# Two transformer layers with stick-breaking, sparse and memory attention and gated MLP

A Trainium2 kernel in raw Bass, and a series of changes to it. Each change is traced through the code, then its result is given.

SP streams weight pieces into a ring of four `raw` buffers; ACT rounds each piece to `hi`, DVE subtracts to get `lo`, and PE accumulates three products per tile into PSUM banks. `PLAN` is a static schedule that attaches further steps of each engine to the ticks of this stream, and counting semaphores order the engines. After each output projection, ACT squares the banks into `ss` while DVE multiplies them by a gain row into `y`. The row sums give `rpost`, and the scaled `y` is added to the residual `x` in four column blocks for each of two token tiles. For the last norm, `last_tile` finishes one token tile at a time, and SP sends each block of `x` to `out` when `x_new` reaches its count.

## The inputs

The reference program's inputs, by name, type and shape:

~~~text
x: float32 [1, 256, 2048]
mem: float32 [1, 256, 2048]
positions: int32 [1, 256]
norm_g: float32 [2, 5, 2048]
w_in_sb: float32 [1, 2048, 5120]
w_in_nsa: float32 [1, 2048, 3620]
cmp_pe: float32 [1, 2, 32, 128]
cmp_w1: float32 [1, 2, 4096, 256]
cmp_w2: float32 [1, 2, 256, 128]
w_mem_kv: float32 [2, 2048, 1024]
w_o: float32 [2, 2048, 2048]
w_ffn_gate: float32 [2, 2048, 5632]
w_ffn_up: float32 [2, 2048, 5632]
ffn_conv_w: float32 [2, 3, 5632]
ffn_conv_b: float32 [2, 5632]
w_ffn_down: float32 [2, 5632, 2048]
~~~

## The kernel

This version passes the check below. Parts that the changes do not touch are left out, as marked.

~~~python
import itertools
from contextlib import ExitStack
import numpy as np
import concourse.bass as bass
from concourse import mybir
F32 = mybir.dt.float32
F32R = mybir.dt.float32r
BF16 = mybir.dt.bfloat16
I32 = mybir.dt.int32
ACT = mybir.ActivationFunctionType
ALU = mybir.AluOpType
AX_X = mybir.AxisListType.X
P = 128
T = 256
D = 2048
DT = D // P
DFF = 5632
FT = DFF // P
W = 512
HEADS, MEM_HEADS, GROUPS = 12, 4, 2
HPG = HEADS // GROUPS
CMP_STRIDE, CMP_LEN = 16, 32
NC = T // CMP_STRIDE - 1
SCALE = P ** -0.5
EPS = 1e-6
NEG = -1e30
GUARD = -1e29
RING = 4
LEAD = 3
PAIRS = DFF // W
MAGIC = 1.5 * 2.0 ** 23
TWO_PI_PARTS = (6.28125, 1.93500518798828125e-3, 3.01991598e-7)
C_IDENT, C_NEGL, C_NEGONES, C_FREQ = 0, P, 2 * P, 3 * P
C_SEL = 3 * P + P // 2
C_ONES, C_EPS, C_HALFPI = (C_SEL + 2 * NC + k for k in (0, 2, 3))
C_PERM = C_SEL + 2 * NC + 4
C_COLS = C_PERM + 2 * P
M_IDENT, M_STICK, M_CAUSAL, M_CMP = 0, P, 2 * P, 3 * P
M_COLS = 3 * P + 2 * CMP_STRIDE
BY_BLOCKS = ["mem0k", "qm0"] + [f"{n}{i}" for i in range(3) for n in "qk"]
class Chunk:
    def __init__(self, name, w, ci, x, banks, kts=range(0, DT, 2), kind="wide", gate=None):
        self.name, self.w, self.ci, self.x, self.banks = name, w, ci, x, banks
        self.kts, self.kind, self.gate = list(kts), kind, gate
        self.ticks = []
    @property
    def last(self):
        return self.ticks[-1]
class Plan:
    def __init__(self):
        self.pieces, self.chunks = [], {}
        self.steps = {e: {} for e in ("pe", "act", "dve", "pool", "sp")}
        self.staged, self.direct = [], []
    def chunk(self, *a, **k):
        c = Chunk(*a, **k)
        self.chunks[c.name] = c
        return c
    def put(self, c, p):
        c.ticks.append(len(self.pieces))
        self.pieces.append((c, p))
    def run(self, c):
        for p in range(len(c.kts)):
            self.put(c, p)
    def at(self, name, p=-1, off=0):
        return self.chunks[name].ticks[p] + off
    def do(self, tick, step, *args, on):
        for e in on.split():
            self.steps[e].setdefault(tick, []).append((step, args))
# ... lines 69 to 137 left out
    def keep(name, dest, scale="h"):
        k = len(s.direct)
        s.direct.append((name, dest, scale))
        do(at(name), "keep", k, on="act")
    def post(k, names, feeds):
        last = at(names[3])
        for c, n in enumerate(names if k == 1 else names[:3]):
            do(at(n), "ychunk", k, c, on="act dve")
        do(at(names[3], 1), "warm", k, on="act")
        do(at(names[0], 5), "gain_row", k, on="sp")
        if not feeds:
            for t in range(2):
                do(last, "last_tile", t, on="act dve")
            return
        if k == 1:
            do(last, "post", k, on="act dve")
        else:
            do(last - 3, "tile", k, 0, on="act dve")
            do(last, "tile", k, 1, on="act dve")
        late = [0, 0, 1, 2]
        for c in range(4):
            if c:
                do(last + late[c], "xscale", k, c, on="act")
            if c or k == 1:
                do(last + late[c], "xadd", k, c, on="dve")
            if c == 0 and k % 2 == 0:
                do(last, "keep_busy", 16, on="pe")
            for j in (2 * c, 2 * c + 1):
                do(last + feeds[j], "turnx", k + 1, j, on="pe act dve")
        for c in range(4):
            do(last + feeds[7] - 3 + c, "xsq", k + 1, c, on="act")
        do(last + feeds[7] + 1, "rx", k + 1, on="act dve")
        if k % 2 == 0:
            do(last + feeds[7] + 3, "rxturn", k + 1, on="pe dve")
# ... lines 172 to 208 left out
        def evacuate(name, tick):
            k = len(s.staged)
            s.staged.append((name, None, "ffn", 0, "p"))
            do(tick, "evac", k, on="act")
# ... lines 213 to 276 left out
PLAN = schedule()
def build(nc, A):
    with ExitStack() as ctx:
        def sb(name, shape, dt=F32, stack=ctx):
            return stack.enter_context(nc.sbuf_tensor(name, shape, dt))
        def sem(name):
            return ctx.enter_context(nc.semaphore(name))
        views = itertools.count()
        def region(tensors):
            v = next(views)
            with ExitStack() as over:
                return [sb(f"{n}_{v}", s, dt, over) for n, s, dt in tensors]
# ... lines 289 to 299 left out
        vcmp, hs, ehid, eg, hidp = region([
            ("vcmp", [P, GROUPS, P], F32), ("hs", [P, 2, 2, 2 * NC], F32), ("ehid", [P, 3, 4 * NC], F32),
            ("eg", [P, 2, 3 * HEADS], F32), ("hidp", [P, T], F32)])
        mem_d, = region([("mem_d", [P, 4, T], F32)])
        cv = sb("cv", [P, 2, W])
        mf = sb("mf", [P, 2, W])
        cst = sb("cst", [P, C_COLS])
        msk = sb("msk", [P, M_COLS], BF16)
        gains = sb("gains", [P, 2, 3, DT])
        ss, xs = sb("ss", [P, 2, 4]), sb("xs", [P, 2, 4])
        tot, xtot, root, rpost, rx, rxp, rmem, nrx = (sb(n, [P, 2]) for n in (
            "tot", "xtot", "root", "rpost", "rx", "rxp", "rmem", "nrx"))
        mxs, nb, sums, guard, rs, wgt = (sb(n, [P, 8]) for n in ("mxs", "nb", "sums", "guard", "rs", "wgt"))
        neg = sb("neg", [P, 2 * P], F32R)
        pos, posf = sb("pos", [P, 2], I32), sb("posf", [P, 2])
        sb("line", [P, 88])
        mid, = region([("mid", [P, FT, 2, T], F32R)])
        _, taps = region([("mid_front", [P, FT - 4, 2, T], F32R), ("taps", [P, 4, W], F32)])
        o, q4, k4 = region([("o", [P, DT, 2, T], F32R), ("q4", [P, 2, 4, T], F32), ("k4", [P, 2, 4, T], F32)])
        _, _, kT, kc, vc = region([
            ("o_a", [P, DT, 2, T], F32R), ("q4_a", [P, 2, 4, T], F32), ("kT", [P, GROUPS, 2, T + 16], F32),
            ("kc", [P, GROUPS, T], F32), ("vc", [P, GROUPS, T], F32)])
        blk0, blk1, blkf0, blkf1, gt = region([
            ("blk0", [P, CMP_LEN, 4 * NC], F32R), ("blk1", [P, CMP_LEN, 4 * NC], F32R),
            ("blkf0", [P, CMP_LEN, 2 * NC], F32), ("blkf1", [P, CMP_LEN, 2 * NC], F32), ("gt", [P, T], F32)])
        common = [("gap", [P, 64], F32), ("km", [P, MEM_HEADS, T], F32), ("vm", [P, 2, W], F32), ("qm", [P, MEM_HEADS, T], F32),
                  ("pm", [P, 2, T], F32), ("ptm", [P, 2, T], F32)]
        (amem, memT, _, km, vm, qm, pm, ptm, v4, ab, rl, sph, spl, aw, row0) = region(
            [("amem", [P, DT, 2, T], F32R), ("memT", [P, DT, T], F32), *common, ("v4", [P, 2, 2, W], F32),
             ("ab", [P, 384], F32), ("rl", [P, 384], F32), ("sph", [P, 384], F32R), ("spl", [P, 384], F32R), ("aw", [P, 384], F32),
             ("row0", [P, D], F32)])
        shadow = [("o_b", [P, DT, 2, T], F32R), ("memT_b", [P, DT, T], F32)] + [(n + "_b", s, d) for n, s, d in common]
        (v1, cosf, sinf, ropeD, w2, pe, ps0, ps1, psc, pts, ptw, G) = region(
            shadow + [("v1", [P, 2, W], F32), ("cosf", [P, 2, P], F32), ("sinf", [P, 2, P], F32),
                      ("ropeD", [P, 2, 2, W], F32), ("w2", [P, 2, 2, P], F32),
                      ("pe", [P, 2, CMP_LEN], F32), ("ps0", [P, 2, P], F32), ("ps1", [P, 2, T], F32),
                      ("psc", [P, 2, 16], F32), ("pts", [P, W], F32), ("ptw", [P, W], F32),
                      ("G", [P, HEADS, 6], F32)])[len(shadow):]
        row2, = region(shadow + [("v1_c", [P, 2, W], F32), ("row2", [P, D], F32)])[len(shadow) + 1:]
        ang, red, tmp = region(shadow + [("v1_d", [P, 2, W], F32), ("cos_d", [P, 2, P], F32), ("sin_d", [P, 2, P], F32),
                                         ("ang", [P, P], F32), ("red", [P, P], F32), ("tmp", [P, P], F32)])[-3:]
        msq, = region(shadow + [("msq", [P, 2, 4 * T], F32)])[len(shadow):]
        sb("region", [P, FT, 2, T], F32R)
        blk, blkf = [blk0, blk1], [blkf0, blkf1]
        quarters = [[memT[:, 4 * q:4 * q + 4, :] for q in range(4)], [m[:] for m in (mem_a, mem_b, mem_c, mem_d)]]
        rows = [row0, row_h, row2, row_h]
        operand = {"h": h, "amem": amem, "o": o, "mid": mid}
        B = [ctx.enter_context(nc.psum_tensor(f"bank{b}", [P, W], F32)) for b in range(8)]
        landed = [sem(f"landed{k}") for k in range(RING)]
        hi_done, lo_done, piece_done = sem("hi_done"), sem("lo_done"), sem("piece_done")
        staged, roped = sem("staged"), sem("roped")
        turned, copied, kept = sem("turned"), sem("copied"), sem("kept")
        xturned, xhi_done, h_done = sem("xturned"), sem("xhi_done"), sem("h_done")
        mhi_done, mlo_done = sem("mhi_done"), sem("mlo_done")
        msq_act, msq_done, msum_done, mroot_done, rmem_done = (sem(n) for n in (
            "msq_act", "msq_done", "msum_done", "mroot_done", "rmem_done"))
        y_sq, y_gain, root_y, rpost_done = sem("y_sq"), sem("y_gain"), sem("root_y"), sem("rpost_done")
        tile0_done, idle_set = sem("tile0_done"), sem("idle_set")
        xhi_first, h_first = sem("xhi_first"), sem("h_first")
        tot_done, y_scaled, x_new = sem("tot_done"), sem("y_scaled"), sem("x_new")
        x_sq, xtot_done, root_x, rx_done = sem("x_sq"), sem("xtot_done"), sem("root_x"), sem("rx_done")
        conv_step, conv_done, silu_done, mf_done = sem("conv_step"), sem("conv_done"), sem("silu_done"), sem("mf_done")
        s_taps, s_shift, mturned = sem("s_taps"), sem("s_shift"), sem("mturned")
        rxp_ready, rxp_done = sem("rxp_ready"), sem("rxp_done")
        midhi_done, mid_done = sem("midhi_done"), sem("mid_done")
        ms_ready, mb_ready, me_ready, mp_ready, mt_ready, mpt_ready, mv_ready, mo_done = (sem(n) for n in (
            "ms_ready", "mb_ready", "me_ready", "mp_ready", "mt_ready", "mpt_ready", "mv_ready", "mo_done"))
        z_ready, abs_ready, ln_ready, sp_ready, c_ready, a_ready = (sem(n) for n in (
            "z_ready", "abs_ready", "ln_ready", "sp_ready", "c_ready", "a_ready"))
        neg_done = sem("neg_done")
        pv_ready, ho_done = sem("pv_ready"), sem("ho_done")
        ns_ready, nb0_ready, nb1_ready, ne0_ready, ne1_ready, np_ready, nt_ready, npt_act, npt_dve = (sem(n) for n in (
            "ns_ready", "nb0_ready", "nb1_ready", "ne0_ready", "ne1_ready", "np_ready", "nt_ready", "npt_act", "npt_dve"))
        gt_done, gtT_done, gexp_done, g_done = sem("gt_done"), sem("gtT_done"), sem("gexp_done"), sem("g_done")
        win_done, blkhi_done, blk_done = sem("win_done"), sem("blkhi_done"), sem("blk_done")
        hid_evac, hidT_done, hexp_done, hs_done = sem("hid_evac"), sem("hidT_done"), sem("hexp_done"), sem("hs_done")
        cmpm_done, cmp_done = sem("cmpm_done"), sem("cmp_done")
        ang_done, sin_done, cos_done, trig_done = sem("ang_done"), sem("sin_done"), sem("cos_done"), sem("trig_done")
        s_gains, s_small, s_x = sem("s_gains"), sem("s_small"), [sem(f"s_x{t}") for t in range(2)]
        s_xt = [sem(f"s_xt{q}") for q in range(4)]
        s_mem = [sem(f"s_mem{q}") for q in range(4)]
        s_first, s_first_mem, s_second_mem, warm_set = (sem(n) for n in ("s_first", "s_first_mem", "s_second_mem", "warm_set"))
        first_whi, first_wlo, first_mhi, first_mlo = (sem(n) for n in ("first_whi", "first_wlo", "first_mhi", "first_mlo"))
        s_row, s_l1, s_out = sem("s_row"), sem("s_l1"), sem("s_out")
        act_step, dve_step, pool_step = sem("act_step"), sem("dve_step"), sem("pool_step")
        ident = cst[:, C_IDENT:C_IDENT + P]
        identb, stick_mask = msk[:, M_IDENT:M_IDENT + P], msk[:, M_STICK:M_STICK + P]
        causal_mask = msk[:, M_CAUSAL:M_CAUSAL + P]
        def col(c):
            return cst[:, c:c + 1]
        SMALL = 16 * 2
        L1_LOADS = 16 * 3
        TICKS = len(PLAN.pieces)
        APART = {t: name for name in ("o03", "o13", "d13") for t in PLAN.chunks[name].ticks[-RING:]}
        NORMS = [0, 2, 3, 5, 7]
        FEED_GAIN = [(0, 0), (0, 2), (1, 0), (1, 2)]
        ROPED = [k for k, v in enumerate(PLAN.staged) if v[3]]
        PARTS = {k: sum(v[3] for v in PLAN.staged[:k + 1]) for k in ROPED}
        COPIED = [k for k, v in enumerate(PLAN.staged) if v[2] != "ffn"]
        ON_PE = [k for k in COPIED if PLAN.staged[k][0] not in BY_BLOCKS]
        FFN = [k for k, v in enumerate(PLAN.staged) if v[2] == "ffn"]
        def kv_piece(c, p):
            return A[c.w][c.ci] if c.kind == "gates" else A[c.w][c.ci, c.kts[p] // (4 if c.kind == "cmp" else 2)]
        def size(c):
            return DT * 3 * HEADS if c.kind == "gates" else 2 * W
        def steps(engine, tick):
            return PLAN.steps[engine].get(tick, ())
        def half(t):
            return slice(t * P, (t + 1) * P)
        def scale_of(scale):
            return {"m": rmem, "h": rx, "p": rxp}[scale]
        def fed_from(f, j, q):
            if f % 2 and j < 2:
                return (6 + q, 0) if j == 0 else (5, q * T)
            return 6 + j % 2, q * T
        def by_parity(f, a):
            return a.rearrange("p (m j) -> p j m", j=2) if f % 2 else a
        def ordered(f, a):
            return a.rearrange("p (j m) -> p j m", j=2) if f % 2 else a
        def feed_of(c):
            return 1 + (c.last >= PLAN.at("g0.0")) + (c.last >= PLAN.at("kcvc")) + (c.last >= PLAN.at("g1.0"))
        block = ctx.enter_context(nc.Block())
        @block.sync
        def _(sp_):
            def load(n):
                c, p = PLAN.pieces[n]
                k = n % RING
                if n == 0:
                    sp_.dma_start(raw[0][:, 0:W], kv_piece(c, p)[:, 0:W]).then_inc(s_first, 16)
                    sp_.dma_start(memT[:, 0:1, :], A["memT"][:, 0:1, :]).then_inc(s_first_mem, 16)
                    sp_.dma_start(raw[0][:, W:2 * W], kv_piece(c, p)[:, W:2 * W]).then_inc(landed[0], 16)
                    sp_.dma_start(memT[:, 1:2, :], A["memT"][:, 1:2, :]).then_inc(s_second_mem, 16)
                    return
                if n >= RING:
                    sp_.wait_ge(lo_done, n - RING + 1)
                sp_.dma_start(raw[k][:, 0:size(c)], kv_piece(c, p)).then_inc(landed[k], 16)
            def load_mem(l, q):
                if l:
                    sp_.wait_ge(mf_done, 2 * PAIRS)
                    sp_.wait_ge(piece_done, PLAN.at(f"u0.{PAIRS - 1}") + 1)
                if (l, q) == (0, 0):
                    sp_.dma_start(memT[:, 2:4, :], A["memT"][:, 2:4, :]).then_inc(s_mem[q], 16)
                else:
                    sp_.dma_start(quarters[l][q], A["memT"][:, 4 * q:4 * q + 4, :]).then_inc(s_mem[q], 16)
            def load_xt(q):
                sp_.dma_start(xT[:, 4 * q:4 * q + 4, 1, :], A["xT"][:, 4 * q:4 * q + 4, :]).then_inc(s_xt[q], 16)
            def load_x(t):
                sp_.dma_start(x[:, t, :], A["x"][:, t, :]).then_inc(s_x[t], 16)
            def gain_row(k):
                if k in (1, 3):
                    sp_.wait_ge(piece_done, PLAN.at(f"u{k // 2}.{PAIRS - 1}") + 1)
                elif k == 2:
                    sp_.wait_ge(roped, PARTS[ROPED[-1]])
                sp_.dma_start(rows[k][:], A["post_gains"][k]).then_inc(s_row, 16)
            def small1():
                sp_.wait_ge(piece_done, PLAN.at("d03") + 1)
                sp_.dma_start(pos[:], A["positions"]).then_inc(s_l1, 16)
                sp_.dma_start(w2[:], A["cmp_w2"]).then_inc(s_l1, 16)
                sp_.dma_start(pe[:], A["cmp_pe"]).then_inc(s_l1, 16)
            def taps_row(n, part):
                l, i = divmod(n, PAIRS)
                if i:
                    sp_.wait_ge(conv_done, n)
                else:
                    sp_.wait_ge(y_gain, 8 * (2 * l + 1))
                rs_ = slice(2 - 2 * part, 4 - 2 * part)
                sp_.dma_start(taps[:, rs_, :], A["taps"][l, i][:, rs_, :]).then_inc(s_taps, 16)
            def shift(n):
                k = FFN[2 * n]
                sp_.wait_ge(staged, 2 * k + 2)
                for p0, p1 in ((0, P - 16), (P - 16, P - 1)):
                    sp_.dma_start(st[p0 + 1:p1 + 1, (k + 1) % 2, :, :], st[p0:p1, k % 2, :, :]).then_inc(s_shift, 16)
                sp_.dma_start(st[0:1, (k + 1) % 2, :, :], A["zeros"]).then_inc(s_shift, 16)
            does = {"gain_row": gain_row, "load_mem": load_mem, "load_xt": load_xt, "load_x": load_x, "small1": small1, "taps": taps_row, "shift": shift}
            for n in range(TICKS):
                load(n)
                for step, args in steps("sp", n):
                    does[step](*args)
            for t in range(2):
                for c in range(4):
                    sp_.wait_ge(x_new, 8 * 3 + 4 * t + c + 1)
                    sp_.dma_start(A["out"][:, t, c * W:(c + 1) * W], x[:, t, c * W:(c + 1) * W]).then_inc(s_out, 16)
            sp_.wait_ge(s_out, 16 * 8)
        @block.tensor
        def _(pe_):
            mm, tr = nc.tensor.matmul, nc.tensor.transpose
            bank_read = {}
            def take(b, by, value):
                if b in bank_read:
                    pe_.wait_ge(*bank_read[b])
                bank_read[b] = (by, value)
            def add(out, lhsT, rhs, first=False, last=True):
                return mm(out, lhsT, rhs, start=first, stop=last, skip_group_check=True)
            where_staged = {v[0]: k for k, v in enumerate(PLAN.staged)}
            where_kept = {v[0]: k for k, v in enumerate(PLAN.direct)}
            def take_banks(c):
                for t, b in enumerate(c.banks):
                    if c.name in where_staged:
                        take(b, staged, 2 * where_staged[c.name] + t + 1)
                    elif c.name in where_kept:
                        take(b, kept, 2 * where_kept[c.name] + t + 1)
                    else:
                        n = 4 * (2 * int(c.name[1]) + (c.name[0] == "d")) + int(c.name[2])
                        take(b, y_sq if t and c.name not in ("o03", "o13") else y_gain, 2 * n + 2)
            def wide(c, p, n):
# ... lines 505 to 519 left out
                for q in range(2):
# ... lines 521 to 526 left out
                        pe_.wait_ge(mlo_done, 1)
                    for t in range(2):
                        out, kt = B[c.banks[t]][:, :], kt0 + q
                        add(out, u[:, kt, 0, half(t)], w_hi, first, False)
                        add(out, u[:, kt, 0, half(t)], w_lo, False, False)
                        m = add(out, u[:, kt, 1, half(t)], w_hi, False, last)
                m.then_inc(piece_done, 1)
            def apart(c, p, n):
                u = operand[c.x]
                def tile(t, n, p):
                    k = n % RING
                    for q in range(2):
                        w_hi, w_lo = (w[k][:, q * W:(q + 1) * W] for w in (hi, lo))
                        out, kt = B[c.banks[t]][:, :], c.kts[p] + q
                        add(out, u[:, kt, 0, half(t)], w_hi, False, False)
                        add(out, u[:, kt, 0, half(t)], w_lo, False, False)
                        m = add(out, u[:, kt, 1, half(t)], w_hi, False, p == len(c.kts) - 1 and q == 1)
                    return m
                if n == c.ticks[-RING]:
                    for i in range(RING):
                        pe_.wait_ge(lo_done, n + i + 1)
                        m = tile(0, n + i, p + i)
                    m.then_inc(tile0_done, 1)
                tile(1, n, p).then_inc(piece_done, 1)
            def first_feed(c, n):
                take_banks(c)
                f, k = c.gate[1], n % RING
                for q in range(2):
                    w_hi, w_lo = (w[k][:, q * W:(q + 1) * W] for w in (hi, lo))
                    pe_.wait_ge(*((xhi_done, 8 * f + 1) if q else (xhi_first, f // 2 + 1)))
                    for t in range(2):
                        add(B[c.banks[t]][:, :], h[:, q, 0, half(t)], w_hi, q == 0, False)
                        add(B[c.banks[t]][:, :], h[:, q, 0, half(t)], w_lo, False, False)
                    pe_.wait_ge(*((h_done, 8 * f + 1) if q else (h_first, f // 2 + 1)))
                    for t in range(2):
                        m = add(B[c.banks[t]][:, :], h[:, q, 1, half(t)], w_hi, False, False)
                m.then_inc(piece_done, 1)
            def gates(c, p, n):
                b, k = c.banks[0], n % RING
                take(b, gt_done, 1)
                out = B[b][0:3 * HEADS, 0:T]
                for kt in range(DT):
# ... lines 569 to 571 left out
                    m = add(out, lo[k][:, at], h[:, kt, 0, :], False, kt == DT - 1)
                m.then_inc(piece_done, 1)
            def compress(c, p, n):
                b, k = c.banks[0], n % RING
# ... lines 576 to 579 left out
                for q in range(4):
                    at = slice(q * T, (q + 1) * T)
                    add(out, blk[c.ci][:, 4 * p + q, :], hi[k][:, at], p == 0 and q == 0, False)
                    m = add(out, blk[c.ci][:, 4 * p + q, :], lo[k][:, at], False, p == 7 and q == 3)
                m.then_inc(piece_done, 1)
            def msum():
                take(4, mroot_done, 1)
# ... lines 587 to 593 left out
            def turnx(f, j):
                pe_.wait_ge(x_new, 8 * (f - 1) + (j + 1 if j < 2 else j // 2 * 2 + 2))
                for b in sorted({fed_from(f, j, q)[0] for q in range(2)}):
                    take(b, h_done, 8 * f + j + 1)
# ... lines 598 to 616 left out
            def rxturn(f):
                take(5, rxp_done, f + 1)
                pe_.wait_ge(rx_done, f + 1)
                for j in range(2):
                    m = add(B[5][:, 2 * j:2 * j + 2], cst[:, C_PERM + j * P:C_PERM + (j + 1) * P], rx[:, :], j == 0)
                m.then_inc(rxp_ready, 1)
            def keep_busy(count):
                pe_.wait_ge(*bank_read[4])
                for _ in range(count):
                    add(B[4][:, 0:2 * P], neg[:, 0:P], neg[:, :], True)
            def copied_at(name):
                return 2 * COPIED.index(where_staged[name]) + 2
# ... lines 629 to 650 left out
            def stickA(hd):
                s, k = hd // 4 % 2, hd % 4
                S = B[4]
# ... lines 654 to 659 left out
            def stickB(hd):
                S = B[4]
# ... lines 662 to 732 left out
            def nsaC(hd):
                g = hd // HPG
                O = B[4]
# ... lines 736 to 766 left out
        def _(act_):
            act = nc.scalar.activation
            done = [0]
            def finish(ins):
                ins.then_inc(act_step, 1)
                done[0] += 1
                act_.wait_ge(act_step, done[0])
# ... lines 774 to 776 left out
            def first_pieces():
# ... lines 778 to 782 left out
                act_.wait_ge(landed[0], 16)
                act(hi[0][:, W:2 * W], raw[0][:, W:2 * W], ACT.Copy).then_inc(hi_done, 1)
                act_.wait_ge(s_second_mem, 16)
                act(amem[:, 1, 0, :], memT[:, 1, :], ACT.Copy, scale=gains[:, 0, 2, 1:2]).then_inc(mhi_done, 1)
            def round_piece(n):
# ... lines 788 to 792 left out
                if n >= RING:
                    act_.wait_ge(piece_done, n - RING + 1)
                act(hi[k][:, 0:w], raw[k][:, 0:w], ACT.Copy).then_inc(hi_done, 1)
            def feed_mem(l, j):
                if (l, j) == (0, 0):
# ... lines 798 to 800 left out
                if l:
                    act_.wait_ge(piece_done, PLAN.at("d03", 7) + 1)
                for q in range(2):
                    kt = 2 * j + q
# ... lines 805 to 807 left out
            def mem_square(q):
                if q >= 2:
                    act_.wait_ge(msq_done, q - 1)
                act_.wait_ge(s_mem[q], 16)
                act(msq[:, min(q, 1), :], quarters[0][q].rearrange("p k t -> p (k t)"), ACT.Square).then_inc(msq_act, 1)
            def msum():
                act_.wait_ge(s_small, SMALL)
                act(neg[:], cst[:, C_NEGL:C_NEGL + 2 * P], ACT.Copy).then_inc(neg_done, 1)
                act_.wait_ge(msum_done, 1)
                act(root[:], B[4][:, 0:4].rearrange("p (t o) -> p t o", o=2)[:, :, 0], ACT.Sqrt, bias=col(C_EPS),
                    scale=1.0 / D).then_inc(mroot_done, 1)
            def feed_x(j):
                act_.wait_ge(s_xt[j // 2], 16)
                for q in range(2):
                    kt = 2 * j + q
                    m = act(h[:, kt, 0, :], xT[:, kt, 1, :], ACT.Copy, scale=gains[:, 0, 0, kt:kt + 1])
                m.then_inc(xhi_done, 1)
# ... lines 825 to 837 left out
            def xsq(f, c):
# ... lines 839 to 841 left out
                else:
                    act_.wait_ge(x_new, 8 * (f - 1) + 2 * c + 2)
                for t in range(2):
                    if c:
# ... lines 846 to 848 left out
            def rx_root(f):
                act_.wait_ge(xtot_done, f + 1)
                act(root[:], xtot[:], ACT.Sqrt, bias=col(C_EPS), scale=1.0 / D).then_inc(root_x, 1)
            def evac(k):
# ... lines 853 to 860 left out
                else:
                    act_.wait_ge(rx_done, feed_of(c))
                act_.wait_ge(piece_done, c.last + 1)
                if k >= 2 and PLAN.staged[k - 2][0] in BY_BLOCKS:
                    act_.wait_ge(copied, 2 * COPIED.index(k - 2) + 2)
# ... lines 866 to 868 left out
            def keep(k):
# ... lines 870 to 876 left out
                else:
                    act_.wait_ge(rx_done, feed_of(c))
                act_.wait_ge(piece_done, c.last + 1)
                for t in range(2):
                    act(to[:, t, :], B[c.banks[t]][:, :], ACT.Copy, scale=scale_of(scale)[:, t:t + 1])\
                        .then_inc(kept, 1)
            def ychunk(k, i):
                c = PLAN.chunks["od"[k % 2] + f"{k // 2}{i}"]
                n = 4 * k + i
                if i:
                    act_.wait_ge(y_sq, 2 * n)
                act_.wait_ge(piece_done, c.last + 1)
                act(mf[:, 0, :], B[c.banks[0]][:, :], ACT.Square, accum_out=ss[:, 0, i:i + 1]).then_inc(y_sq, 1)
                act_.wait_ge(y_gain, 2 * n + 1)
                act(mf[:, 1, :], B[c.banks[1]][:, :], ACT.Square, accum_out=ss[:, 1, i:i + 1]).then_inc(y_sq, 1)
            def last_square(k, t):
                c = PLAN.chunks[("o03", None, "o13", "d13")[k]]
                n = NORMS[k] + t + 1
                act_.wait_ge(y_sq, 8 * k + 6)
                if t:
                    act_.wait_ge(piece_done, c.last + 1)
                else:
                    act_.wait_ge(tile0_done, (1, None, 2, 3)[k])
                act(mf[:, t, :], B[c.banks[t]][:, :], ACT.Square, accum_out=ss[:, t, 3:4]).then_inc(y_sq, 1)
                act_.wait_ge(tot_done, n)
                act(root[:, t:t + 1], tot[:, t:t + 1], ACT.Sqrt, bias=col(C_EPS), scale=1.0 / D).then_inc(root_y, 1)
            def tile(k, t):
                last_square(k, t)
            def last_tile(t):
                last_square(3, t)
                act_.wait_ge(rpost_done, NORMS[3] + t + 1)
                for c in (1, 2, 3):
                    act_.wait_ge(y_gain, 31 + t if c == 3 else 30)
                    act(y[:, c, t, :], y[:, c, t, :], ACT.Copy, scale=rpost[:, t:t + 1]).then_inc(y_scaled, 1)
            def warm(k):
                act(guard[:, 7:8], col(C_EPS), ACT.Sqrt)
            def post(k):
                act_.wait_ge(tot_done, NORMS[k + 1])
                act(root[:], tot[:], ACT.Sqrt, bias=col(C_EPS), scale=1.0 / D).then_inc(root_y, 1)
            def xscale(k, c):
                act_.wait_ge(rpost_done, NORMS[k + 1])
                act_.wait_ge(y_gain, 8 * k + 2 * c + 2)
                for t in range(2):
                    act(y[:, c, t, :], y[:, c, t, :], ACT.Copy, scale=rpost[:, t:t + 1]).then_inc(y_scaled, 1)
            def memA(g):
                act_.wait_ge(mb_ready, g + 1)
                for t in range(2):
                    act(pm[:, t, :], B[4][:, t * T:(t + 1) * T], ACT.Exp, bias=nb[:, t:t + 1], scale=SCALE,
                        accum_out=sums[:, t:t + 1]).then_inc(me_ready, 1)
            def memB(g):
                act_.wait_ge(mt_ready, g + 1)
                act(ptm[:].rearrange("p a t -> p (a t)"), B[6][:, :], ACT.Copy).then_inc(mpt_ready, 1)
# ... lines 929 to 934 left out
            def stickB(hd):
                act_.wait_ge(c_ready, hd + 1)
                act(aw[:], B[4][:, 0:384], ACT.Exp, scale=SCALE).then_inc(a_ready, 1)
            def silu(n):
                act_.wait_ge(conv_done, n + 1)
                for t in range(2):
                    act(cv[:, t, :], cv[:, t, :], ACT.Silu).then_inc(silu_done, 1)
# ... lines 942 to 955 left out
            def gates():
                act_.wait_ge(piece_done, PLAN.at("gates") + 1)
                act(gt[0:3 * HEADS, :], B[4][0:3 * HEADS, 0:T], ACT.Copy).then_inc(gt_done, 1)
            def gatesT():
# ... lines 960 to 964 left out
            def windows(k):
                act_.wait_ge(win_done, k + 1)
                act(blk[k][:, :, 0:2 * NC], blkf[k][:], ACT.Copy).then_inc(blkhi_done, 1)
            def hidden(k):
                act_.wait_ge(piece_done, PLAN.at(f"cmp{k}") + 1)
                act(hidp[0:4 * NC, :], B[5 - k][0:4 * NC, 0:T], ACT.Copy).then_inc(hid_evac, 1)
            def hidT(k):
                act_.wait_ge(hidT_done, k + 1)
                act(ehid[:, 0, :], B[5 - k][:, 0:4 * NC], ACT.Exp, scale=-1.0).then_inc(hexp_done, 1)
# ... lines 974 to 986 left out
            def nsaB(hd):
                act_.wait_ge(nt_ready, 2 * hd + 1)
                act(pts[:], B[6][:, :], ACT.Copy).then_inc(npt_act, 1)
            does = {"feed_mem": feed_mem, "msum": msum, "feed_x": feed_x, "turnx": turnx, "mem_square": mem_square, "xsq": xsq, "xscale": xscale, "rx": rx_root, "evac": evac,
                    "keep": keep, "ychunk": ychunk, "warm": warm, "tile": tile, "last_tile": last_tile, "post": post, "memA": memA, "memB": memB,
# ... lines 992 to 1000 left out
        def _(dve):
# ... lines 1002 to 1004 left out
            def finish(ins):
                ins.then_inc(dve_step, 1)
                count[0] += 1
                dve.wait_ge(dve_step, count[0])
            nc.vector.memset(guard[:], 0.0).then_inc(warm_set, 1)
            nc.vector.memset(st[:, 0, 0, :], 0.0).then_inc(idle_set, 1)
            def memory_rest(kt):
                return stt(amem[:, kt, 1, :], memT[:, kt, :], gains[:, 0, 2, kt:kt + 1], amem[:, kt, 0, :].bitcast(F32),
                           ALU.mult, ALU.subtract)
            def first_pieces():
                dve.wait_ge(first_whi, 1)
                tt(lo[0][:, 0:W], raw[0][:, 0:W], hi[0][:, 0:W].bitcast(F32), ALU.subtract).then_inc(first_wlo, 1)
                dve.wait_ge(s_gains, 16)
                dve.wait_ge(first_mhi, 1)
                memory_rest(0).then_inc(first_mlo, 1)
                dve.wait_ge(hi_done, 1)
                tt(lo[0][:, W:2 * W], raw[0][:, W:2 * W], hi[0][:, W:2 * W].bitcast(F32), ALU.subtract).then_inc(lo_done, 1)
                dve.wait_ge(mhi_done, 1)
                memory_rest(1).then_inc(mlo_done, 1)
            def split_piece(n):
# ... lines 1025 to 1028 left out
                dve.wait_ge(hi_done, n + 1)
                tt(lo[k][:, 0:w], raw[k][:, 0:w], hi[k][:, 0:w].bitcast(F32), ALU.subtract).then_inc(lo_done, 1)
            def feed_mem(l, j):
                if (l, j) == (0, 0):
# ... lines 1033 to 1039 left out
            def mem_square(q):
                if q:
                    dve.wait_ge(msq_act, q + 1)
                    tt(msq[:, 0, :], msq[:, 0, :], msq[:, 1, :], ALU.add).then_inc(msq_done, 1)
            def msum():
                dve.wait_ge(mroot_done, 1)
                nc.vector.reciprocal(rmem[:], root[:]).then_inc(rmem_done, 1)
            def feed_x(j):
                dve.wait_ge(xhi_done, j + 1)
# ... lines 1049 to 1067 left out
            def rx_inverse(f):
                dve.wait_ge(x_sq, 8 * (f + 1))
                nc.vector.reduce_sum(xtot[:], xs[:], AX_X).then_inc(xtot_done, 1)
                dve.wait_ge(root_x, f + 1)
                nc.vector.reciprocal(rx[:], root[:]).then_inc(rx_done, 1)
                if f == 2:
                    dve.wait_ge(rx_done, f + 1)
                    ts(nrx[:], rx[:], -1.0, None, ALU.mult).then_inc(g_done, 1)
# ... lines 1076 to 1102 left out
            def rope(k, part):
                H = PLAN.staged[k][3]
# ... lines 1105 to 1117 left out
            def ychunk(k, i):
                c = PLAN.chunks["od"[k % 2] + f"{k // 2}{i}"]
                n = 4 * k + i
                if i == 0:
                    dve.wait_ge(s_row, 16 * (k + 1))
                row = rows[k][:, i * W:(i + 1) * W]
                dve.wait_ge(piece_done, c.last + 1)
                tt(y[:, i, 1, :], B[c.banks[1]][:, :], row, ALU.mult).then_inc(y_gain, 1)
                dve.wait_ge(y_sq, 2 * n + 1)
                tt(y[:, i, 0, :], B[c.banks[0]][:, :], row, ALU.mult).then_inc(y_gain, 1)
            def post(k):
                dve.wait_ge(y_sq, 8 * (k + 1))
                nc.vector.reduce_sum(tot[:], ss[:], AX_X).then_inc(tot_done, 1)
                dve.wait_ge(root_y, NORMS[k + 1])
                nc.vector.reciprocal(rpost[:], root[:]).then_inc(rpost_done, 1)
            def last_norm(k, t):
                n = NORMS[k] + t + 1
                dve.wait_ge(y_sq, 8 * k + 7 + t)
                nc.vector.reduce_sum(tot[:, t:t + 1], ss[:, t, :], AX_X).then_inc(tot_done, 1)
                dve.wait_ge(root_y, n)
                nc.vector.reciprocal(rpost[:, t:t + 1], root[:, t:t + 1]).then_inc(rpost_done, 1)
                dve.wait_ge(rpost_done, n)
            def last_gain(k, t):
                c = PLAN.chunks[("o03", None, "o13", "d13")[k]]
                tt(y[:, 3, t, :], B[c.banks[t]][:, :], rows[k][:, 3 * W:4 * W], ALU.mult).then_inc(y_gain, 1)
            def first_add(k, t, j):
                part = slice(j * T, (j + 1) * T)
                return stt(x[:, t, part], y[:, 0, t, part], rpost[:, t:t + 1], x[:, t, part], ALU.mult, ALU.add)
            def tile(k, t):
                last_norm(k, t)
                for j in range(2):
                    m = first_add(k, t, j)
                    if t:
                        m.then_inc(x_new, 1)
                last_gain(k, t)
            def last_tile(t):
                last_norm(3, t)
                for j in range(2):
                    m = first_add(3, t, j)
                m.then_inc(x_new, 1)
                last_gain(3, t)
                for c in (1, 2, 3):
                    dve.wait_ge(y_scaled, 18 + 3 * t + c)
                    at = x[:, t, c * W:(c + 1) * W]
                    tt(at, at, y[:, c, t, :], ALU.add).then_inc(x_new, 1)
            def xadd(k, c):
                if c == 0:
                    dve.wait_ge(rpost_done, NORMS[k + 1])
                    for j in range(2):
                        part = slice(j * T, (j + 1) * T)
                        for t in range(2):
                            m = stt(x[:, t, part], y[:, 0, t, part], rpost[:, t:t + 1], x[:, t, part], ALU.mult, ALU.add)
                        m.then_inc(x_new, 1)
                    return
                for t in range(2):
                    dve.wait_ge(y_scaled, 6 * k + 2 * (c - 1) + t + 1)
                    at = x[:, t, c * W:(c + 1) * W]
                    tt(at, at, y[:, c, t, :], ALU.add).then_inc(x_new, 1)
            def memA(g):
                dve.wait_ge(ms_ready, g + 1)
                finish(nc.vector.reduce_max(mxs[:, 0:2], B[4][:].rearrange("p (t m) -> p t m", t=2), AX_X))
                ts(nb[:, 0:2], mxs[:, 0:2], -SCALE, None, ALU.mult).then_inc(mb_ready, 1)
# ... lines 1180 to 1185 left out
            def split_out(k, src, by):
                finish(ts(o[:, k, 0, :], src, 1.0, None, ALU.mult))
                tt(o[:, k, 1, :], src, o[:, k, 0, :].bitcast(F32), ALU.subtract).then_inc(by, 1)
            def memC(g):
                dve.wait_ge(mv_ready, g + 1)
                split_out(HEADS + g % MEM_HEADS, B[5][:, 0:T], mo_done)
# ... lines 1192 to 1198 left out
            def stickC(hd):
                dve.wait_ge(pv_ready, hd + 1)
                split_out(hd, B[5][:, 0:T], ho_done)
            def conv(n, part):
# ... lines 1203 to 1206 left out
                def after(m):
                    dve.wait_ge(conv_step, steps_before + m)
# ... lines 1209 to 1217 left out
                elif part == 2:
                    tt(mf[:, 1, :], g[:, 0, :], taps[:, 1, :], ALU.mult).then_inc(conv_step, 1)
                    after(3)
                    tt(cv[:, 1, :], cv[:, 1, :], mf[:, 1, :], ALU.add).then_inc(conv_step, 1)
                elif part == 3:
                    dve.wait_ge(s_shift, 48 * (n + 1))
                    tt(mf[:, 0, :], later[:, 1, :], taps[:, 1, :], ALU.mult).then_inc(conv_step, 1)
                    after(5)
                    tt(cv[:, 0, :], cv[:, 0, :], mf[:, 0, :], ALU.add).then_inc(conv_step, 1)
                elif part == 4:
                    tt(later, later, row[0], ALU.mult).then_inc(conv_step, 1)
# ... lines 1229 to 1231 left out
            def gateup(n):
                k = FFN[2 * n + 1]
                for t in range(2):
                    dve.wait_ge(silu_done, 2 * n + t + 1)
                    dve.wait_ge(staged, 2 * k + t + 1)
                    tt(mf[:, t, :], st[:, k % 2, t, :], cv[:, t, :], ALU.mult).then_inc(mf_done, 1)
            def turnmid(n, r):
                dve.wait_ge(mf_done, 2 * n + 2)
# ... lines 1240 to 1253 left out
            def rxturn(f):
                dve.wait_ge(rxp_ready, f // 2 + 1)
                for t in range(2):
                    at = slice(t * P // 2, (t + 1) * P // 2)
                    copy(rxp[at, :], B[5][at, 0:4].rearrange("p (j t) -> p j t", t=2)[:, :, t]).then_inc(rxp_done, 1)
# ... lines 1259 to 1311 left out
            def nsaB(hd):
                dve.wait_ge(nt_ready, 2 * hd + 2)
                copy(ptw[:], B[7][:, :]).then_inc(npt_dve, 1)
            def nsaC(hd):
                dve.wait_ge(pv_ready, HEADS + hd + 1)
                split_out(hd, B[4][:, 0:T], ho_done)
# ... lines 1318 to 1330 left out
            def finish(ins):
                ins.then_inc(pool_step, 1)
                count[0] += 1
                pool.wait_ge(pool_step, count[0])
# ... lines 1335 to 1357 left out
def kernel(x, mem, positions, norm_g, w_in_sb, w_in_nsa, cmp_pe, cmp_w1, cmp_w2, w_mem_kv, w_o,
# ... lines 1359 to 1362 left out
    def wide(w):
        k, n = w.shape
        return w.reshape(k // T, 2, P, n // W, W).transpose(3, 0, 2, 1, 4).reshape(n // W, k // T, P, 2 * W)
    def token_major(a):
        return np.asarray(a)[0].reshape(2, P, D).transpose(1, 0, 2)
# ... lines 1368 to 1423 left out
    A = {n: nc.dram_tensor("in_" + n, a.shape, mybir.dt.from_np(a.dtype), kind="ExternalInput").ap()
         for n, a in arrays.items()}
    A["out"] = nc.dram_tensor("out", (P, 2, D), F32, kind="ExternalOutput").ap()
# ... lines 1427 to 1430 left out
~~~

## The check

Each version is built for the chip and then run in the instruction-level simulator with its race detector on. The run must end, and the outputs must be finite and agree with the reference within bounds. A version can fail by a data race (a PSUM bank conflict among them), a semaphore race, a deadlock, NaN or inf, wrong values, a read of memory that it has not written, or a refusal by the build. The simulator fills memory that was never written with NaN and refuses most reads of bytes that still belong to an earlier tile.

## Change 1, to the kernel above

This one passes the check and is taken as given; a later change starts from it.

~~~diff
--- before.py
+++ after.py
@@ -354,7 +354,7 @@
         msq_act, msq_done, msum_done, mroot_done, rmem_done = (sem(n) for n in (
             "msq_act", "msq_done", "msum_done", "mroot_done", "rmem_done"))
         y_sq, y_gain, root_y, rpost_done = sem("y_sq"), sem("y_gain"), sem("root_y"), sem("rpost_done")
-        tile0_done, idle_set = sem("tile0_done"), sem("idle_set")
+        tile0_done, half_done, idle_set = sem("tile0_done"), sem("half_done"), sem("idle_set")
         xhi_first, h_first = sem("xhi_first"), sem("h_first")
         tot_done, y_scaled, x_new = sem("tot_done"), sem("y_scaled"), sem("x_new")
         x_sq, xtot_done, root_x, rx_done = sem("x_sq"), sem("xtot_done"), sem("root_x"), sem("rx_done")
~~~

## Change 2, on top of change 1

~~~diff
--- before.py
+++ after.py
@@ -306,13 +306,13 @@
         cst = sb("cst", [P, C_COLS])
         msk = sb("msk", [P, M_COLS], BF16)
         gains = sb("gains", [P, 2, 3, DT])
-        ss, xs = sb("ss", [P, 2, 4]), sb("xs", [P, 2, 4])
+        ss, xs = sb("ss", [P, 2, 8]), sb("xs", [P, 2, 4])
         tot, xtot, root, rpost, rx, rxp, rmem, nrx = (sb(n, [P, 2]) for n in (
             "tot", "xtot", "root", "rpost", "rx", "rxp", "rmem", "nrx"))
         mxs, nb, sums, guard, rs, wgt = (sb(n, [P, 8]) for n in ("mxs", "nb", "sums", "guard", "rs", "wgt"))
         neg = sb("neg", [P, 2 * P], F32R)
         pos, posf = sb("pos", [P, 2], I32), sb("posf", [P, 2])
-        sb("line", [P, 88])
+        sb("line", [P, 80])
         mid, = region([("mid", [P, FT, 2, T], F32R)])
         _, taps = region([("mid_front", [P, FT - 4, 2, T], F32R), ("taps", [P, 4, W], F32)])
         o, q4, k4 = region([("o", [P, DT, 2, T], F32R), ("q4", [P, 2, 4, T], F32), ("k4", [P, 2, 4, T], F32)])
@@ -533,11 +533,11 @@
                 m.then_inc(piece_done, 1)
             def apart(c, p, n):
                 u = operand[c.x]
-                def tile(t, n, p):
+                def tile(t, n, p, cols=slice(0, W)):
                     k = n % RING
                     for q in range(2):
-                        w_hi, w_lo = (w[k][:, q * W:(q + 1) * W] for w in (hi, lo))
-                        out, kt = B[c.banks[t]][:, :], c.kts[p] + q
+                        w_hi, w_lo = (w[k][:, q * W + cols.start:q * W + cols.stop] for w in (hi, lo))
+                        out, kt = B[c.banks[t]][:, cols], c.kts[p] + q
                         add(out, u[:, kt, 0, half(t)], w_hi, False, False)
                         add(out, u[:, kt, 0, half(t)], w_lo, False, False)
                         m = add(out, u[:, kt, 1, half(t)], w_hi, False, p == len(c.kts) - 1 and q == 1)
@@ -547,7 +547,11 @@
                         pe_.wait_ge(lo_done, n + i + 1)
                         m = tile(0, n + i, p + i)
                     m.then_inc(tile0_done, 1)
-                tile(1, n, p).then_inc(piece_done, 1)
+                if p < len(c.kts) - 1:
+                    tile(1, n, p).then_inc(piece_done, 1)
+                    return
+                tile(1, n, p, slice(0, T)).then_inc(half_done, 1)
+                tile(1, n, p, slice(T, W)).then_inc(piece_done, 1)
             def first_feed(c, n):
                 take_banks(c)
                 f, k = c.gate[1], n % RING
@@ -894,10 +898,13 @@
                 n = NORMS[k] + t + 1
                 act_.wait_ge(y_sq, 8 * k + 6)
                 if t:
+                    act_.wait_ge(half_done, (1, None, 2, 3)[k])
+                    act(mf[:, 1, 0:T], B[c.banks[1]][:, 0:T], ACT.Square, accum_out=ss[:, 1, 3:4])
                     act_.wait_ge(piece_done, c.last + 1)
+                    act(mf[:, 1, T:W], B[c.banks[1]][:, T:W], ACT.Square, accum_out=ss[:, 1, 4:5]).then_inc(y_sq, 1)
                 else:
                     act_.wait_ge(tile0_done, (1, None, 2, 3)[k])
-                act(mf[:, t, :], B[c.banks[t]][:, :], ACT.Square, accum_out=ss[:, t, 3:4]).then_inc(y_sq, 1)
+                    act(mf[:, 0, :], B[c.banks[0]][:, :], ACT.Square, accum_out=ss[:, 0, 3:4]).then_inc(y_sq, 1)
                 act_.wait_ge(tot_done, n)
                 act(root[:, t:t + 1], tot[:, t:t + 1], ACT.Sqrt, bias=col(C_EPS), scale=1.0 / D).then_inc(root_y, 1)
             def tile(k, t):
@@ -1127,13 +1134,15 @@
                 tt(y[:, i, 0, :], B[c.banks[0]][:, :], row, ALU.mult).then_inc(y_gain, 1)
             def post(k):
                 dve.wait_ge(y_sq, 8 * (k + 1))
-                nc.vector.reduce_sum(tot[:], ss[:], AX_X).then_inc(tot_done, 1)
+                nc.vector.reduce_sum(tot[:], ss[:, :, 0:4], AX_X).then_inc(tot_done, 1)
                 dve.wait_ge(root_y, NORMS[k + 1])
                 nc.vector.reciprocal(rpost[:], root[:]).then_inc(rpost_done, 1)
             def last_norm(k, t):
                 n = NORMS[k] + t + 1
                 dve.wait_ge(y_sq, 8 * k + 7 + t)
-                nc.vector.reduce_sum(tot[:, t:t + 1], ss[:, t, :], AX_X).then_inc(tot_done, 1)
+                nc.vector.reduce_sum(tot[:, t:t + 1], ss[:, t, 0:4 + t], AX_X).then_inc(tot_done, 1)
+                if k == 3:
+                    last_gain(3, t)
                 dve.wait_ge(root_y, n)
                 nc.vector.reciprocal(rpost[:, t:t + 1], root[:, t:t + 1]).then_inc(rpost_done, 1)
                 dve.wait_ge(rpost_done, n)
@@ -1152,10 +1161,7 @@
                 last_gain(k, t)
             def last_tile(t):
                 last_norm(3, t)
-                for j in range(2):
-                    m = first_add(3, t, j)
-                m.then_inc(x_new, 1)
-                last_gain(3, t)
+                stt(x[:, t, 0:W], y[:, 0, t, :], rpost[:, t:t + 1], x[:, t, 0:W], ALU.mult, ALU.add).then_inc(x_new, 1)
                 for c in (1, 2, 3):
                     dve.wait_ge(y_scaled, 18 + 3 * t + c)
                     at = x[:, t, c * W:(c + 1) * W]
~~~

The change splits the last piece of tile 1 in `apart` and its Square into column halves, widens `ss`, shortens `line`, and reworks `last_norm` and `last_tile`. Two things are to be checked: whether ACT's read of `B[c.banks[1]]` after `half_done` is kept apart from PE's writes to that bank, and whether `last_norm` sums `ss` only after both halves' `accum_out` have landed.

PE's `tile(1, n, p, slice(0, T))` ends by raising `half_done`. With no wait between, `tile(1, n, p, slice(T, W))` issues six more matmuls, three for each `q`, into columns 256 to 511 of `B[c.banks[1]]`. A bank is `[P, W]` in F32, 512 × 4 = 2048 bytes per partition, so both halves lie in one bank across the same 128 partitions. ACT waits for `half_done`, at 1 for `k` 0, and then squares columns `0:T`; its wait for `piece_done` stands only after that Square. Nothing orders the Square against the six matmuls.

Disjoint columns do not keep them apart. The Trainium skill's page on PSUM counts a collision per bank and 32-partition quadrant, whichever columns are touched, and reports wrong data for the reader.

At the second place, DVE waits for `y_sq` at `8 * k + 8`. Tile 1's single increment sits on the second Square, behind the first in ACT's FIFO queue, and `ss[:, t, 0:4 + t]` takes in columns 3 and 4. Those counts agree; the unordered use of the bank is the fault.

Verdict: it fails with a data race.

Result: the version failed with a data race.

~~~text
PsumBankConflict: PSUM bank conflict (core 0): Activation READ(bank3) and the earlier PE WRITE(bank3) both use PSUM bank 3, partitions 0-31, and nothing orders them: the earlier instruction is PE instruction #1731 and engine Activation is only synchronized with PE instructions through #1725. Two engines may not access one 2048-byte PSUM bank within the same 32-partition quadrant at the same time, reads included and whether or not their bytes overlap (here partitions 0-127 on PE and 0-127 on Activation): the bank is one single-ported RAM per partition and the hardware does not arbitrate. On trn2 the NEFF runs to completion and NRT reports TRAINIUM_NC_ERROR_TYPE_PSUM_COLLISION (NRT_EXEC_COMPLETED_WITH_ERR, code 1004), a colliding read can return corrupted data and a colliding Activation or DVE write is mostly dropped; measured for every pairing of a PE write, an Activation read or write and a DVE read or write in one block, clean across quadrants and across banks. Order the two with a semaphore wait, or put them on different banks. (neuron-cc's scheduler fences such pairs, in a pass concourse does not run; Tile serializes the accesses to each PSUM bank.)
[cut]
~~~

## Change 3, to the kernel above

~~~diff
--- before.py
+++ after.py
@@ -392,6 +392,7 @@
         TICKS = len(PLAN.pieces)
         APART = {t: name for name in ("o03", "o13", "d13") for t in PLAN.chunks[name].ticks[-RING:]}
         NORMS = [0, 2, 3, 5, 7]
+        LAST_ORDER = [(0, 1, 2, 3), (3, 0, 1, 2)]
         FEED_GAIN = [(0, 0), (0, 2), (1, 0), (1, 2)]
         ROPED = [k for k, v in enumerate(PLAN.staged) if v[3]]
         PARTS = {k: sum(v[3] for v in PLAN.staged[:k + 1]) for k in ROPED}
@@ -905,8 +906,8 @@
             def last_tile(t):
                 last_square(3, t)
                 act_.wait_ge(rpost_done, NORMS[3] + t + 1)
-                for c in (1, 2, 3):
-                    act_.wait_ge(y_gain, 31 + t if c == 3 else 30)
+                for c in (1, 2) if t else (1, 2, 3):
+                    act_.wait_ge(y_gain, 31 if c == 3 else 30)
                     act(y[:, c, t, :], y[:, c, t, :], ACT.Copy, scale=rpost[:, t:t + 1]).then_inc(y_scaled, 1)
             def warm(k):
                 act(guard[:, 7:8], col(C_EPS), ACT.Sqrt)
@@ -1134,6 +1135,8 @@
                 n = NORMS[k] + t + 1
                 dve.wait_ge(y_sq, 8 * k + 7 + t)
                 nc.vector.reduce_sum(tot[:, t:t + 1], ss[:, t, :], AX_X).then_inc(tot_done, 1)
+                if k == 3:
+                    last_gain(3, t)
                 dve.wait_ge(root_y, n)
                 nc.vector.reciprocal(rpost[:, t:t + 1], root[:, t:t + 1]).then_inc(rpost_done, 1)
                 dve.wait_ge(rpost_done, n)
@@ -1152,14 +1155,13 @@
                 last_gain(k, t)
             def last_tile(t):
                 last_norm(3, t)
-                for j in range(2):
-                    m = first_add(3, t, j)
-                m.then_inc(x_new, 1)
-                last_gain(3, t)
-                for c in (1, 2, 3):
-                    dve.wait_ge(y_scaled, 18 + 3 * t + c)
+                for c in LAST_ORDER[t]:
                     at = x[:, t, c * W:(c + 1) * W]
-                    tt(at, at, y[:, c, t, :], ALU.add).then_inc(x_new, 1)
+                    if c == 0 or (c == 3 and t):
+                        stt(at, y[:, c, t, :], rpost[:, t:t + 1], at, ALU.mult, ALU.add).then_inc(x_new, 1)
+                    else:
+                        dve.wait_ge(y_scaled, 18 + 3 * t + c)
+                        tt(at, at, y[:, c, t, :], ALU.add).then_inc(x_new, 1)
             def xadd(k, c):
                 if c == 0:
                     dve.wait_ge(rpost_done, NORMS[k + 1])
~~~

The change has DVE's `last_tile` follow `LAST_ORDER`, moves `last_gain` into `last_norm` for `k == 3`, and scales tile 1's column block 3 on DVE. Two things are to be checked: whether each `x_new` count that SP awaits before an `out` transfer follows the final write to that block of `x`, and whether `y[:, 3, 1, :]` is complete when `stt` reads it.

Each of the three earlier norms raises `x_new` by 8, so it stands at 24 when `last_tile(0)` starts. Every block then adds one. Tile 0 follows `(0, 1, 2, 3)` and gives 25 to 28, which match SP's `8 * 3 + 4 * t + c + 1`. Tile 1 follows `(3, 0, 1, 2)`: block 3 gives 29, block 0 gives 30, block 1 gives 31 and block 2 gives 32. SP's loop is untouched and still runs `for c in range(4)`, so it sends block 0 at 29. Block 3's `stt` releases that transfer, and DVE's write of `x[:, 1, 0:W]` is the next instruction, unordered with the read. Blocks 1 and 2 are sent one count early as well, at 30 and 31.

`y[:, 3, 1, :]` is written by `last_gain(3, 1)` inside `last_norm`. A `reciprocal` and a wait for `rpost_done`, which that `reciprocal` raises, follow before `stt` reads it. ACT's loop for `t` 1 stops at `c` 2, so nothing else rewrites the block. That place holds; the output transfer races on `x`.

Verdict: it fails with a data race.

Result: the version failed with a data race.

~~~text
RaceCondition: Single-core race (core 0)
READ(x) without proper synchronization with prior op WRITE(x) which is DVE instruction #2159, but this READ is only synchronized with DVE instructions through #2158. The current op is SDMA packets on HWDGE queue of SP (qSPDynamicHW) engines 0,1,2,3,4,5,6,7,8,9,10,11,12,13,14,15 (#915 on engine 0).
Prior Instruction I-20580 : DVE TensorScalarPtr out=[dt.float32@x_set+2048:[[4096, 128], [1, 512]]] in=[dt.float32@y_1_set+512:[[4096, 128], [1, 512]], dt.float32@rpost_set+1:[[2, 128], [1, 1]], dt.float32@x_set+2048:[[4096, 128], [1, 512]]] op0=AluOpType.mult reverse0=False op1=AluOpType.add reverse1=False apply_transpose=False is_tensor_scalar_addr=False is_scalar_tensor_tensor=True is_tensor_tensor_scan=False negate_second_output=False  update:S[x_new]++1
[cut]
~~~

## Change 4, to the kernel above

~~~diff
--- before.py
+++ after.py
@@ -306,13 +306,13 @@
         cst = sb("cst", [P, C_COLS])
         msk = sb("msk", [P, M_COLS], BF16)
         gains = sb("gains", [P, 2, 3, DT])
-        ss, xs = sb("ss", [P, 2, 4]), sb("xs", [P, 2, 4])
+        ss, xs = sb("ss", [P, 2, 8]), sb("xs", [P, 2, 4])
         tot, xtot, root, rpost, rx, rxp, rmem, nrx = (sb(n, [P, 2]) for n in (
             "tot", "xtot", "root", "rpost", "rx", "rxp", "rmem", "nrx"))
         mxs, nb, sums, guard, rs, wgt = (sb(n, [P, 8]) for n in ("mxs", "nb", "sums", "guard", "rs", "wgt"))
         neg = sb("neg", [P, 2 * P], F32R)
         pos, posf = sb("pos", [P, 2], I32), sb("posf", [P, 2])
-        sb("line", [P, 88])
+        sb("line", [P, 80])
         mid, = region([("mid", [P, FT, 2, T], F32R)])
         _, taps = region([("mid_front", [P, FT - 4, 2, T], F32R), ("taps", [P, 4, W], F32)])
         o, q4, k4 = region([("o", [P, DT, 2, T], F32R), ("q4", [P, 2, 4, T], F32), ("k4", [P, 2, 4, T], F32)])
@@ -392,6 +392,7 @@
         TICKS = len(PLAN.pieces)
         APART = {t: name for name in ("o03", "o13", "d13") for t in PLAN.chunks[name].ticks[-RING:]}
         NORMS = [0, 2, 3, 5, 7]
+        LAST_ORDER = [(0, 1, 2, 3), (3, 0, 1, 2)]
         FEED_GAIN = [(0, 0), (0, 2), (1, 0), (1, 2)]
         ROPED = [k for k, v in enumerate(PLAN.staged) if v[3]]
         PARTS = {k: sum(v[3] for v in PLAN.staged[:k + 1]) for k in ROPED}
@@ -476,8 +477,8 @@
                 for step, args in steps("sp", n):
                     does[step](*args)
             for t in range(2):
-                for c in range(4):
-                    sp_.wait_ge(x_new, 8 * 3 + 4 * t + c + 1)
+                for i, c in enumerate(LAST_ORDER[t]):
+                    sp_.wait_ge(x_new, 8 * 3 + 4 * t + i + 1)
                     sp_.dma_start(A["out"][:, t, c * W:(c + 1) * W], x[:, t, c * W:(c + 1) * W]).then_inc(s_out, 16)
             sp_.wait_ge(s_out, 16 * 8)
         @block.tensor
@@ -905,8 +906,8 @@
             def last_tile(t):
                 last_square(3, t)
                 act_.wait_ge(rpost_done, NORMS[3] + t + 1)
-                for c in (1, 2, 3):
-                    act_.wait_ge(y_gain, 31 + t if c == 3 else 30)
+                for c in (1, 2) if t else (1, 2, 3):
+                    act_.wait_ge(y_gain, 31 if c == 3 else 30)
                     act(y[:, c, t, :], y[:, c, t, :], ACT.Copy, scale=rpost[:, t:t + 1]).then_inc(y_scaled, 1)
             def warm(k):
                 act(guard[:, 7:8], col(C_EPS), ACT.Sqrt)
@@ -1134,6 +1135,8 @@
                 n = NORMS[k] + t + 1
                 dve.wait_ge(y_sq, 8 * k + 7 + t)
                 nc.vector.reduce_sum(tot[:, t:t + 1], ss[:, t, :], AX_X).then_inc(tot_done, 1)
+                if k == 3:
+                    last_gain(3, t)
                 dve.wait_ge(root_y, n)
                 nc.vector.reciprocal(rpost[:, t:t + 1], root[:, t:t + 1]).then_inc(rpost_done, 1)
                 dve.wait_ge(rpost_done, n)
@@ -1152,14 +1155,13 @@
                 last_gain(k, t)
             def last_tile(t):
                 last_norm(3, t)
-                for j in range(2):
-                    m = first_add(3, t, j)
-                m.then_inc(x_new, 1)
-                last_gain(3, t)
-                for c in (1, 2, 3):
-                    dve.wait_ge(y_scaled, 18 + 3 * t + c)
+                for c in LAST_ORDER[t]:
                     at = x[:, t, c * W:(c + 1) * W]
-                    tt(at, at, y[:, c, t, :], ALU.add).then_inc(x_new, 1)
+                    if c == 0 or (c == 3 and t):
+                        stt(at, y[:, c, t, :], rpost[:, t:t + 1], at, ALU.mult, ALU.add).then_inc(x_new, 1)
+                    else:
+                        dve.wait_ge(y_scaled, 18 + 3 * t + c)
+                        tt(at, at, y[:, c, t, :], ALU.add).then_inc(x_new, 1)
             def xadd(k, c):
                 if c == 0:
                     dve.wait_ge(rpost_done, NORMS[k + 1])
~~~

The change has DVE's `last_tile` and SP's output loop follow `LAST_ORDER`, moves `last_gain` into `last_norm` for `k == 3`, widens `ss`, and shortens `line`. Two things are to be checked: whether each `x_new` count that SP awaits follows the final write to the block it sends, and whether every element of `ss` summed in `post` and `last_norm` has been written.

`x_new` is 24 before `last_tile(0)`, 8 from each of three norms. DVE's loop over `LAST_ORDER[t]` adds one per block: 25 to 28 for blocks 0 to 3 of tile 0, then 29 for block 3, 30 for block 0, 31 for block 1 and 32 for block 2 of tile 1. SP now enumerates the same tuples and waits for `8 * 3 + 4 * t + i + 1`, so each transfer waits for the count that its own block's final write raises. The first place holds.

`ss` grows from 4 to 8 columns per tile, 32 more bytes, and `line` gives up 8 × 4 = 32 bytes. ACT's `accum_out` targets are unchanged: `ychunk` fills column `i`, 0 to 3, and `last_square` fills `3:4`. The diff adds no writer for columns 4 to 7.

The readers still take the full width: `ss[:, t, :]` in `last_norm` and `ss[:]` in `post`. The first is reached in `tile(0, 0)`, where `y_sq` at 7 covers four columns while `reduce_sum` reads eight. Four of them were never written, and on a chip their leftover contents would enter the norm.

Verdict: it reads memory that it has not written, or goes out of bounds.

Result: the version read memory that it had not written, or went out of bounds.

~~~text
RuntimeError: Attempt to read data for sbuf tensor ss (id: 40) accessed memory that's partially uninitialized
~~~
